# A change to a kernel

A Trainium2 kernel in raw Bass. Each change is traced through the code before it is run; then its result is given, and at the end why.

## The inputs

From the reference program:

~~~python
D_MODEL = 1024
BATCH = 1
SEQ = 512
DEPTH = 2
GRID_W = 64
CTX_LEN = 256
CONV_W = 1024
CONV_K = 3
N_HEADS = 8
N_KV_HEADS = 2
HEAD_DIM = 128
GROUP = N_HEADS // N_KV_HEADS
Q_BLOCK = 128
ROPE_THETA = 10000.0
ROPE_AXIS_DIM = HEAD_DIM // 2
ROPE_PAIRS = ROPE_AXIS_DIM // 2
ATTN_SCALE = HEAD_DIM ** -0.5
GLA_HEADS = 4
GLA_DK = D_MODEL // 2
GLA_DV = D_MODEL
GLA_DKH = GLA_DK // GLA_HEADS
GLA_DVH = GLA_DV // GLA_HEADS
GLA_RANK = 16
GLA_TAU = 16.0
GLA_CHUNK = 64
N_BRANCH = 3
EPS = 1e-6
IN_SPLITS = (CONV_W, CONV_W, CONV_W, CONV_W,
             N_HEADS * HEAD_DIM, N_KV_HEADS * HEAD_DIM, N_KV_HEADS * HEAD_DIM,
             N_HEADS * HEAD_DIM,
             GLA_DK, GLA_DK, GLA_DV, GLA_RANK, GLA_RANK, GLA_DV,
             N_BRANCH * D_MODEL)
IN_WIDTH = sum(IN_SPLITS)
DEPTH_2 = 1
HEAD_DIM_2 = 64
A_HEADS = 4
A_VDIM = 2 * HEAD_DIM_2
B_HEADS = 8
B_KV_HEADS = 2
B_WINDOW = 128
C_HEADS = 8
C_KV_HEADS = 2
CMP_BLOCK = 32
CMP_STRIDE = 16
CMP_HIDDEN = 256
def setup_inputs(seed=0):
    out = dict(first_inputs(seed))
    for name, value in second_inputs(seed + 1).items():
        if name != "x":
            out[name + "_2"] = value
    return out
def setup_inputs(seed=0):
    import zlib
    import numpy as np
    out = dict(_drawn_inputs(seed))
    spreads = {}
    factors = {'g_post': 3.087,
     'q_norm_g': 8.0,
     'k_norm_g': 8.0,
     'b_decay_fwd': 8.0,
     'b_decay_bwd': 8.0,
     'gla_norm_g': 7.551,
     'b_gate': 8.0,
     'sinks_2': 50.693,
     'qk_gain_2': 3.066,
     'diff_subln_2': 4.12}
    for name, (base, spread) in spreads.items():
        noise = np.random.default_rng([zlib.crc32(name.encode()), seed]).standard_normal(out[name].shape)
        drawn = base * np.exp(spread * noise) if base else spread * noise
        out[name] = __import__('jax').numpy.asarray(drawn.astype(out[name].dtype))
    for name, factor in factors.items():
        out[name] = (out[name] * factor).astype(out[name].dtype)
    return out
~~~

## The kernel

This version passes the check below. Parts that the changes do not touch are left out, as marked.

~~~python
from contextlib import ExitStack, contextmanager
import numpy as np
import concourse.bass as bass
from concourse import mybir
F32 = mybir.dt.float32
F32R = mybir.dt.float32r
ACT = mybir.ActivationFunctionType
ALU = mybir.AluOpType
AX = mybir.AxisListType
ds = bass.ds
P = 128
D = 1024
KT = D // P
LAT, CTX = 512, 256
ALL = LAT + CTX
LT, CT = LAT // P, CTX // P
NT = LT + CT
DEPTH = 2
HEADS, HD = 8, 128
# ... lines 20 to 36 left out
AQ, AK, AV = 0, 512, 1024
BQ = 1536
BK = BQ + 512
BV = BK + 128
CQ2 = BV + 128
CKV = CQ2 + 512
# ... lines 43 to 47 left out
FF = 4096
R_BADA, R_GPRE, R_GPOST, R_CONV, R_GLAG, R_BG, R_QG, R_KG, R_C = 0, 24, 32, 40, 64, 66, 90, 91, 92
# ... lines 50 to 60 stand in the diff
def constants():
    i = np.arange(P)
    c = {"ident": np.eye(P), "ones": np.ones((P, P)), "blk": (i[:, None] // 64 == i[None] // 64),
# ... lines 64 to 121 left out
        self.eng, self.sem, self.base, self.k = eng, sem, 0, 0
# ... lines 123 to 125 left out
    def settle(self):
        self.eng.wait_ge(self.sem, self.base + self.k)
    @contextmanager
    def loop(self, i, n, per):
        start = self.base + self.k
        self.base, self.k = start + i * per, 0
        yield
        assert self.k == per, (self.k, per)
        self.base, self.k = start + n * per, 0
class Turns:
    def __init__(self, size):
        self.size, self.k, self.add = size, 0, 0
# ... lines 138 to 148 left out
    def loop(self, i, n, per):
        assert per % self.size == 0, per
        start = self.k
        self.add = i * (per // self.size)
        yield
        assert self.k == start + per, (self.k - start, per)
        self.k, self.add = start + n * per, 0
N_INPUTS = 3 + 10 * DEPTH + 5
def two_blocks(nc, a, out, stop=None):
    ctx = ExitStack()
    with ctx:
        def sb(name, shape):
            return ctx.enter_context(nc.sbuf_tensor(name, shape, F32))
        def sem(name):
            return ctx.enter_context(nc.semaphore(name))
# ... lines 164 to 178 left out
        xT = sb_twins("xT", [P, KT, ALL])
        hT = sb_twins("hT", [P, KT, ALL])
        con = sb("con", [P, C_COLS])
        par = [sb(f"par{l}", [P, R_ROWS]) for l in range(DEPTH)]
        par2 = sb("par2", [P, S_ROWS])
        mods = sb("mods", [P, DEPTH * 24, 2])
        scale1 = sb("scale1", [P, KT, 2])
        gpost = sb("gpost", [P, KT, 2])
# ... lines 187 to 215 left out
        ident, ones, blk, anti, rot = (const(n) for n in ("ident", "ones", "blk", "anti", "rot"))
# ... lines 217 to 224 left out
        sqb = take(2, ALL, at=base)
        rs = take(ALL)
# ... lines 227 to 255 left out
        gla = take(2, NT, P)
# ... lines 257 to 298 left out
        tk = take(2, LAT, at=4096)
# ... lines 300 to 321 left out
        hP = parts(xT[:], hT[:])
        yP, accP = parts(roundA, y), parts(roundA, acc)
        y2P = parts(round2, y2)
        h3P = parts(h3, hT[:])
        x_dram = nc.dram_tensor("x_kept", [P, KT, ALL], F32).ap()
# ... lines 327 to 329 left out
        def bank(b, n=512):
            return ps[:, b * 512:b * 512 + n]
        def pair(s, n=ALL):
            return ps[:, s * 1024:s * 1024 + n]
        gE = bank(2, 9 * P).rearrange("p (c m) -> p c m", c=9)
        kturn, s_new = ps[:, 4 * 512 + P:4 * 512 + 2 * P], ps[:, 7 * 512 + DV:8 * 512]
        w_landed = [sem(f"w_landed{s}") for s in range(RING)]
# ... lines 337 to 345 stand in the diff
        x_turned, par_turned = sem("x_turned"), sem("par_turned")
        sq_ready, sq_used, ms_done, rs_ready = sem("sq_ready"), sem("sq_used"), sem("ms_done"), sem("rs_ready")
# ... lines 348 to 364 left out
        in2, tab2_turned, rows_done, rows_kept = sem("in2"), sem("tab2_turned"), sem("rows_done"), sem("rows_kept")
# ... lines 366 to 374 left out
        for kind, g, subs in (("A", 0, ("c0", "c1")), ("B", 0, ("b",)), ("B", 1, ("b",)),
                              ("C", 0, ("sel", "win", "cmp")), ("C", 1, ("sel", "win", "cmp"))):
            for qt in range(LT):
                for sub in subs:
                    lo = max(qt - 1, 0) * P if kind == "B" else 0
# ... lines 380 to 382 left out
                    heads2.append(dict(kind=kind, g=g, qt=qt, sub=sub, lo=lo, w=w, turn=tn,
                                       end=qt == LT - 1 and sub == subs[-1]))
# ... lines 385 to 387 left out
        def mm(o, l, r, first, last):
            return nc.tensor.matmul(o, l, r, start=first, stop=last)
        def row(buf, j, lo=0, hi=None):
            if isinstance(j, int):
                return buf[:, j, lo:hi]
            return buf[:, ds(j, 1), lo:hi].rearrange("p a n -> p (a n)")
# ... lines 394 to 397 left out
        def spans(n):
            return [(0, LAT)] + ([(LAT, ALL)] if n == ALL else [])
# ... lines 400 to 442 left out
        def _(sp):
            tiles = Turns(RING)
            def load(src, kt=KT, m=P):
                if not (isinstance(tiles.number(), int) and tiles.number() < RING):
                    sp.wait_ge(w_used, tiles.number() + 1 - RING)
                v = src.rearrange("(k p) m -> p k m", p=P)
                s = tiles.slot()
                for h in (64, 0):
                    sp.dma_start(ring[h:h + 64, s, 0:kt, 0:m], v[h:h + 64]).then_inc(w_landed[s], 16)
                tiles.next()
            def rows(dst, r, src, c0=0):
# ... lines 454 to 460 left out
            for l in range(DEPTH):
# ... lines 462 to 471 left out
                rows(dst, R_C + 8, as_rows(a["c_ctx"]))
            rows(tab[2], S_GAIN, a["qk_gain_2"][0])
            rows(tab[2], S_GAIN, a["qk_gain_2"][0], c0=64)
# ... lines 475 to 486 stand in the diff
                    load(src[:, ds(c + o, P)])
            for l in range(DEPTH):
                w = a["w_in"][l]
                n = ALL if l == 0 else LAT
# ... lines 491 to 497 stand in the diff
                def load_mod(s, src):
# ... lines 499 to 501 left out
                def conv(i, mods_of=None):
                    for s, c in enumerate((CZ, CC, CX, CB)):
                        load(w[:, i * P + c:i * P + c + P] if isinstance(i, int) else w[:, ds(i * P + c, P)])
                        if mods_of:
                            if not isinstance(i, int) or i > 0:
                                sp.wait_ge(mod_used, i * 4 + (s - 3))
                            else:
                                sp.wait_ge(phase, 3 * phases_to("branch2_0"))
# ... lines 510 to 515 left out
                def branch(b, src, before):
                    for f in range(KT):
                        load(src[:, f * P:(f + 1) * P])
                        if f == 3:
                            sp.wait_ge(phase, 3 * phases_to(before))
# ... lines 521 to 525 left out
                load(w[:, CK:CK + P])
# ... lines 527 to 533 stand in the diff
                        load(w[:, CQ + (h + 1) * P:CQ + (h + 2) * P])
                    load(w[:, CMG + D + h * P:CMG + D + (h + 1) * P])
                    load(w[:, CZA + h * P:CZA + (h + 1) * P])
# ... lines 537 to 553 left out
                else:
                    with sp.Fori(0, KT) as i, tiles.loop(i, KT, 4):
                        conv(i)
# ... lines 557 to 574 stand in the diff
                sp.wait_ge(w_used, tiles.number() + 1 - RING)
# ... lines 576 to 582 left out
            with sp.Fori(0, 4) as i, tiles.loop(i, 4, 4):
                load(w[:, ds(i * P + AQ, P)])
# ... lines 585 to 591 stand in the diff
                    sp.dma_start(wb[:, k], bass.AP(r.tensor, r.offset, [[1, P], [1, LAT]])).then_inc(bias_in, 16)
            for b in range(3):
                wbr = a["w_branch_2"][0, b]
                with sp.Fori(0, KT // 2) as i, tiles.loop(i, KT // 2, 4):
                    for s in range(2):
# ... lines 597 to 600 left out
                        else:
# ... lines 602 to 605 left out
                                    .then_inc(w_landed[tiles.slot()], 16)
# ... lines 607 to 613 stand in the diff
                    load(a["w_up_2"][0][:, ds(i * 512 + s * P, P)])
            with sp.Fori(0, 4) as i, tiles.loop(i, 4, 8):
# ... lines 616 to 623 left out
        def _(pool):
            tiles, splits = Turns(RING), Turns(RING)
            v = nc.gpsimd
            def split(kt=KT, m=P):
# ... lines 628 to 631 left out
                hi = rounded_tile(h)[:, 0:kt, 0:m]
                v.tensor_tensor(hi, raw, ones[:, 0:m].unsqueeze(1).to_broadcast([P, kt, m]), ALU.mult).then_inc(w_rounded, 1)
# ... lines 634 to 666 left out
        def _(pe):
            tiles, uses, splits = Turns(RING), Turns(2), Turns(RING)
            ends = [0]
            norms = [0]
            def phase_end(name):
                pe.drain().then_inc(phase, 1)
                ends[0] += 3
                pe.wait_ge(phase, ends[0])
                return name == stop
            def all_read():
                for s in range(2):
                    pe.wait_ge(pair_free[s], uses.uses_of(s))
            def begin_tile():
                pe.wait_ge(w_split, splits.number() + 1)
# ... lines 681 to 696 left out
            def turned_tile(src, n=ALL, kt=KT, m=P, rows=None, between={}):
                w, s = begin_tile()
# ... lines 699 to 705 stand in the diff
                                extra()
                end_tile(last)
            def token_tile(nt=NT, m=P):
                w, s = begin_tile()
                for t in range(nt):
                    for k in range(KT):
                        last = product_of_parts(pair(s, 1024)[:, t * m:(t + 1) * m],
                                                [x[:, k, t * P:(t + 1) * P] for x in hP], [z[:, k, 0:m] for z in w],
                                                k == 0, k == KT - 1)
                end_tile(last)
            def two_token_tiles(nt, between={}):
                assert splits.slot() == tiles.slot()
                pe.wait_ge(w_split, splits.number() + 2)
# ... lines 719 to 724 left out
                for t in range(nt):
# ... lines 726 to 733 left out
                    for extra in between.get(t, ()):
                        extra()
                last.then_inc(w_used, 2)
# ... lines 737 to 749 stand in the diff
                nc.tensor.transpose(bank(4 + j, n), tab[j][0:n, :], ident[0:n, 0:n]).then_inc(par_turned, 1)
            for f in range(KT):
                pe.wait_ge(pair_free[uses.slot()], uses.earlier())
                for t in range(NT):
                    last = nc.tensor.transpose(pair(uses.slot())[:, t * P:(t + 1) * P],
                                               y_in[:, t, f * P:(f + 1) * P], ident)
                last.then_inc(x_turned, 1)
# ... lines 757 to 768 stand in the diff
                n = ALL if l == 0 else LAT
                qu = QU[l]
                if l == 0:
                    mean_square(ALL)
                    pe.wait_ge(cond_ready, DEPTH)
# ... lines 774 to 783 left out
                    if phase_end("ada0"):
# ... lines 785 to 792 stand in the diff
                        if cond is None:
# ... lines 794 to 806 left out
                def rotate(c, src, free=None):
                    pe.wait_ge(qn_ready, c + 1)
# ... lines 809 to 815 stand in the diff
                                     4: [lambda: rotate(nb + 2, qT[:, 0])]})
                def step(h):
                    kv, last_head = h // 4, h + 1 == HEADS
# ... lines 819 to 822 left out
                    def scores(t):
# ... lines 824 to 827 left out
                        if t < LT:
                            mm(bank(6), qs, kT[:, kv, 0:LAT], True, True)
                            mm(bank(7, CTX), qs, kT[:, kv, LAT:ALL], True, True).then_inc(scores_done, 1)
                        else:
                            mm(bank(6, CTX), qs, kT[:, kv, LAT:ALL], True, True).then_inc(scores_done, 1)
# ... lines 833 to 850 left out
                    for t in range(qu):
                        before, after = table[t]
# ... lines 853 to 993 left out
                else:
                    with pe.Fori(0, KT) as i, tiles.loop(i, KT, 4), uses.loop(i, KT, 4), splits.loop(i, KT, 4):
                        conv(i, None)
                if phase_end(f"conv{l}"):
                    return
# ... lines 999 to 1014 stand in the diff
                pe.wait_ge(rs2_ready, c)
                mm(bank(3, n), m, n2sq[:, 0:n], True, True).then_inc(ms2_done, 1)
# ... lines 1017 to 1038 stand in the diff
                nc.tensor.transpose(bank(6 + kv, 16), posrow[0:16, kv], ident[0:16, 0:16]).then_inc(tab2_turned, 1)
            if phase_end("kv2"):
# ... lines 1041 to 1046 left out
            for kv, w1 in enumerate((w1k, w1v)):
                pe.wait_ge(hid_ready, kv + 1)
# ... lines 1049 to 1144 left out
            for b in range(3):
                with pe.Fori(0, KT // 2) as i, tiles.loop(i, KT // 2, 4), uses.loop(i, KT // 2, 4), splits.loop(i, KT // 2, 4):
                    for s in range(2):
                        turned_tile(hP, LAT)
                        pe.wait_ge(part_lo, parts_made[0])
# ... lines 1150 to 1168 stand in the diff
                for _ in range(2):
                    pe.wait_ge(pair_free[uses.slot()], uses.earlier())
# ... lines 1171 to 1189 left out
        def _(act):
            tiles, uses = Turns(RING), Turns(2)
            own = Steps(act, act_own)
            ends, norms = [0], [0]
            def do(o, i, f, **kw):
                return nc.scalar.activation(o, i, f, **kw)
            def phase_end(name):
                act.drain().then_inc(phase, 1)
                ends[0] += 3
                act.wait_ge(phase, ends[0])
                return name == stop
            def product():
                act.wait_ge(w_used, tiles.number() + 1)
                return uses.slot()
            def release(ins):
                ins.then_inc(pair_free[uses.slot()], 1)
                skip()
            def skip(n=1):
                for _ in range(n):
                    tiles.next()
                    uses.next()
            def last_read():
                k = uses.k - 1
                act.wait_ge(pair_free[k % 2], k // 2 + 1 + uses.add)
            def inverse_root(dst, lnbuf, src, count, sem_read=None):
                ins = do(lnbuf, src, ACT.Ln, scale=1.0 / count, bias=eps)
                if sem_read is None:
                    own(ins)
                    own.settle()
                else:
# ... lines 1220 to 1245 stand in the diff
            for f in range(KT):
                act.wait_ge(x_turned, f + 1)
                do(xT[:, f, :], pair(uses.slot()), ACT.Copy).then_inc(pair_free[uses.slot()], 1)
# ... lines 1249 to 1255 left out
            def keep_gate(b, f, src, n):
                act.wait_ge(gate_kept, 16 * gates_out[0])
                act.wait_ge(zz_done, z_out[0])
                do(stage[:, 0:n], src, ACT.Tanh, scale=0.5, bias=col(half_bg, b * KT + f)).then_inc(gate_tanh, 1)
# ... lines 1260 to 1262 left out
            for l in range(DEPTH):
                n = ALL if l == 0 else LAT
                qu = QU[l]
                if l == 0:
                    for k in range(DEPTH):
                        act.wait_ge(cond_ready, k)
                        do(cond_t, par[k][:, R_C:R_C + 16], ACT.Tanh, scale=0.5).then_inc(cond_tanh, 1)
                    squares(xT, ALL)
                    skip(16)
# ... lines 1272 to 1281 stand in the diff
                        src = pair(uses.slot(), (hi - lo) * 256)
                        release(do(dst[:, lo:hi], src.rearrange("p (t m) -> p t m", m=256), ACT.Copy))
                def square_tile(c, m):
                    p = product()
                    act.wait_ge(qms_done, c)
                    do(qsq[:, 0:m], pair(p, m), ACT.Square).then_inc(qsq_ready, 1)
# ... lines 1288 to 1415 left out
                with act.Fori(0, KT) as i, tiles.loop(i, KT, 4), uses.loop(i, KT, 4):
                    p = product()
                    last_read()
                    do(tha[:, 0:n], pair(p, n), ACT.Tanh, scale=0.5).then_inc(z_tanh, 1)
                    skip()
                    p = product()
                    do(bcopy[:, 0:n], pair(p, n), ACT.Copy).then_inc(pair_free[p], 1)
# ... lines 1423 to 1425 left out
                branch(n)
# ... lines 1427 to 1450 stand in the diff
            nc.scalar.dma_start(rows_dram[12:20], brow[12:20, 0]).then_inc(rows_kept, 16)
            act.wait_ge(rows_kept, 48)
            for kv, (w1, w2) in enumerate(((w1k, w2k), (w1v, w2v))):
                nc.scalar.dma_start(w1, a["cmp_w1_2"][0, kv].rearrange("(j p) h -> p j h", p=P)).then_inc(w1_in, 16)
                nc.scalar.dma_start(posrow[0:16, kv], a["cmp_pos_2"][0, kv].rearrange("(j r) d -> j (r d)", r=2)).then_inc(w1_in, 16)
                for h in (0, 64)[:2 - kv]:
                    nc.scalar.dma_start(w2[:, :, h:h + 64], a["cmp_w2_2"][0, kv].rearrange("(k p) d -> p k d", p=P)).then_inc(w1_in, 16)
            def square2(c, src, n=LAT):
                act.wait_ge(ms2_done, c)
                do(n2sq[:, 0:n], src, ACT.Square).then_inc(sq2_ready, 1)
# ... lines 1461 to 1470 left out
            def normed2(c):
                p = product()
                square2(c, bank(2 * p))
                release(keep(c, bank(2 * p)))
                root2(c, 64)
            def two_out(*dst):
                product()
                tiles.next()
# ... lines 1479 to 1493 stand in the diff
            for kv in range(2):
                act.wait_ge(tab2_turned, kv + 1)
# ... lines 1496 to 1498 left out
            for kv in range(2):
                act.wait_ge(hid_done, kv + 1)
                do(hx[:, 2 * kv, 0:124], bank(6 - 2 * kv, 124), ACT.Copy).then_inc(hx_ready, 1)
                act.wait_ge(gelu_arg, kv + 1)
                do(hx[:, 2 * kv + 1, 0:124], hx[:, 2 * kv + 1, 0:124], ACT.Tanh, scale=GELU).then_inc(gelu_tanh, 1)
# ... lines 1504 to 1510 left out
            with act.Fori(0, 4) as i, tiles.loop(i, 4, 4), uses.loop(i, 4, 4), own.loop(i, 4, 2 * LT + 5):
# ... lines 1512 to 1515 left out
                def exp(n):
# ... lines 1517 to 1519 left out
                    before = [x["turn"] for x in heads2[:max(n - 2, 0)] if x["turn"] is not None] if n >= 4 else []
                    if n >= 4 and heads2[n - 4]["turn"] is not None and heads2[n - 3]["turn"] is not None:
                        before = before[:-1]
# ... lines 1523 to 1528 left out
                def copy(n):
# ... lines 1530 to 1536 left out
                    if u["sub"] == "cmp":
                        ins = do(pTcmp[0:NB2, q0:q0 + P], bank(4 + tn % 2)[0:NB2, 0:P], ACT.Copy)
                    else:
                        k0, k1 = u["lo"] // P, u["lo"] // P + u["w"] // P
                        ins = do(pT2[:, int(u["sub"] == "win"), k0:k1, q0:q0 + P],
# ... lines 1542 to 1559 left out
            for b in range(3):
                with act.Fori(0, KT // 2) as i, tiles.loop(i, KT // 2, 4), uses.loop(i, KT // 2, 4):
                    for s in range(2):
                        p = product()
                        last_read()
                        release(do(tha2, bank(2 * p), ACT.Tanh, scale=0.5))
                        skip()
# ... lines 1567 to 1579 stand in the diff
                    last_read()
# ... lines 1581 to 1588 left out
            for t in range(LT):
                act.wait_ge(out_turned, t + 1)
                do(ob[:, t], pair(uses.slot(), 1024), ACT.Copy).then_inc(out_copied, 1)
# ... lines 1592 to 1594 left out
        def _(dve):
            tiles, uses = Turns(RING), Turns(2)
            own = Steps(dve, dve_own)
            ends, norms = [0], [0]
            v = nc.vector
            def phase_end(name):
                dve.drain().then_inc(phase, 1)
                ends[0] += 3
                dve.wait_ge(phase, ends[0])
                return name == stop
            def stt(o, a0, s, a1, op0, op1):
                return v.scalar_tensor_tensor(out=o, in0=a0, scalar=s, in1=a1, op0=op0, op1=op1)
            def product():
                dve.wait_ge(w_used, tiles.number() + 1)
                return uses.slot()
            def release(ins):
                ins.then_inc(pair_free[uses.slot()], 1)
                skip()
            def skip(n=1):
                for _ in range(n):
                    tiles.next()
                    uses.next()
            def all_read():
                for s in range(2):
                    dve.wait_ge(pair_free[s], uses.uses_of(s))
            def last_read():
                k = uses.k - 1
                dve.wait_ge(pair_free[k % 2], k // 2 + 1 + uses.add)
            parts_made, normed, z_out = [0], [0], [0]
            def keep_rest(dst, src, n):
                for f in range(src.shape[1]):
                    parts_made[0] += 1
# ... lines 1627 to 1639 stand in the diff
                uses.next()
            if phase_end("load"):
                return
            def branch(b, l, n):
                keep_rest(yP, y, n)
                o = BRANCH_AT[b] + 3 * l
                for f in range(KT):
# ... lines 1647 to 1655 left out
                    else:
                        stt(dst, tmp[:, 0:n], 0.5, dst, ALU.mult, ALU.add).then_inc(acc_made, 1)
                dve.wait_ge(acc_made, KT * (o + 1))
            for l in range(DEPTH):
# ... lines 1660 to 1663 left out
                modl = mods[:, 24 * l:24 * l + 24]
# ... lines 1665 to 1686 left out
                if l == 0 and phase_end("ada0"):
                    return
# ... lines 1689 to 1705 stand in the diff
                    stt(dst[:, 0:m], pair(s, m), g, qrs[:, 0:m], ALU.mult, ALU.mult).then_inc(pair_free[s], 1)
                    skip()
                    last_read()
                    v.tensor_tensor(rope_t, dst[:, 0:LAT], cos, ALU.mult).then_inc(qn_ready, 1)
                def rotate_tile(c, dst):
# ... lines 1711 to 1714 left out
                    v.tensor_tensor(dst[:, 0:LAT], rope_t, rope_s, ALU.add).then_inc(q_ready, 1)
# ... lines 1716 to 1883 left out
                with dve.Fori(0, KT) as i, tiles.loop(i, KT, 4), uses.loop(i, KT, 4), own.loop(i, KT, 4 * ns):
# ... lines 1885 to 1893 left out
                    for at, o, w in stretches:
                        ins = v.tensor_tensor(conv_u[:, at + 1:at + 1 + w], bcopy[:, o:o + w], pair(p)[:, o:o + w], ALU.mult)
# ... lines 1896 to 1904 left out
                    stt(tmp[:, 0:n], tmp[:, 0:n], 0.5, conv_t[:, 0:n], ALU.mult, ALU.mult).then_inc(pair_free[p], 1)
# ... lines 1906 to 1908 left out
                    v.tensor_tensor(row(y, i, 0, n), tmp[:, 0:n], pair(p, n), ALU.mult).then_inc(pair_free[p], 1)
                    skip()
                    if l == 0:
                        dve.wait_ge(mod_used, i * 4 + 4)
                        v.tensor_copy(mods[:, ds(i * 4 + 16, 4)], bank(6, 8).rearrange("p (a b) -> p a b", a=4)).then_inc(mod_read, 1)
# ... lines 1914 to 1921 left out
                if phase_end(f"branch0_{l}"):
# ... lines 1923 to 1946 stand in the diff
            v.memset(relb[BUCKETS:BUCKETS + 1], NEG).then_inc(relb_ready, 1)
# ... lines 1948 to 1953 left out
            for k in range(2):
                own(v.tensor_tensor(lamp, lamb[:, 128 * k:128 * k + 64], lamb[:, 128 * k + 64:128 * k + 128], ALU.mult))
                own.settle()
# ... lines 1957 to 1964 stand in the diff
            def gain(g):
                return par2[:, S_GAIN + g:S_GAIN + g + 1]
# ... lines 1967 to 1978 left out
            for kv in range(2):
                for g in range(2):
                    dve.wait_ge(tk_twice, 2 * kv + g + 1)
                    for r in range(2):
# ... lines 1983 to 1985 left out
                        ins = v.tensor_tensor(tpos[half, kv, g * NB2:(g + 1) * NB2], win,
# ... lines 1987 to 2106 left out
            dve.wait_ge(x_back, 48)
            with dve.Fori(0, 2) as i, tiles.loop(i, 2, 4), uses.loop(i, 2, 4):
                for s in range(4):
# ... lines 2110 to 2120 stand in the diff
                    dve.wait_ge(relu_ready, i * 4 + s + 1)
                    release(v.tensor_tensor(row(U, i * 4 + s), rl, bank(2 * p), ALU.mult))
# ... lines 2123 to 2152 left out
~~~

## The check

Each version is built for the chip and then run in the instruction-level simulator with its race detector on. The run must end, and the outputs must be finite and agree with the reference within bounds. A version can fail by a data race, a semaphore race, a deadlock, NaN or inf, wrong values, a read of memory that it has not written, or a refusal by the build. The simulator fills memory that was never written with NaN and refuses most reads of bytes that still belong to an earlier tile.

## Change 1, to the kernel above

~~~diff
--- before.py
+++ after.py
@@ -50,11 +50,11 @@
 R_ROWS = 108
 LAM0 = 0.8 - 0.6
 GELU = float(np.sqrt(2 / np.pi))
-PHASES1 = ["load", "ada0"] + [f"{p}{l}" for l in range(DEPTH)
-                              for p in ("norm", "attn", "branch1_", "gla", "branch2_", "conv", "branch0_", "out", "post")]
-N_PHASES1 = len(PHASES1)
+PHASES = ["load", "ada0"] + [f"{p}{l}" for l in range(DEPTH)
+                             for p in ("attn", "branch1_", "gla", "branch2_", "conv", "branch0_")] \
+    + ["kv2", "cmp", "heads", "branches2", "up", "down", "end"]
 def phases_to(name):
-    return PHASES1.index(name) + 1
+    return PHASES.index(name) + 1
 S_GAIN, S_SUB, S_MIX, S_MLP = 0, 8, 9, 17
 S_ROWS = 25
 RING = 4
@@ -337,9 +337,9 @@
         w_used = sem("w_used")
         w_rounded, w_split = sem("w_rounded"), sem("w_split")
         part_hi, part_lo = sem("part_hi"), sem("part_lo")
-        h_ready, h_hi, h_lo = sem("h_ready"), sem("h_hi"), sem("h_lo")
+        h_ready, h_scaled, h_hi, h_lo = sem("h_ready"), sem("h_scaled"), sem("h_hi"), sem("h_lo")
         mod_landed, mod_used = [sem(f"mod_landed{s}") for s in range(4)], sem("mod_used")
-        x_kept, x_back = sem("x_kept"), sem("x_back")
+        x_kept, x_back, x_new = [sem(f"x_kept{h}") for h in range(2)], sem("x_back"), sem("x_new")
         pair_free = [sem(f"pair_free{s}") for s in range(2)]
         phase, inputs_in, out_done = sem("phase"), sem("inputs_in"), sem("out_done")
         act_own, dve_own = sem("act_own"), sem("dve_own")
@@ -475,12 +475,15 @@
             rows(tab[2], S_SUB, a["diff_subln_2"])
             rows(tab[2], S_MIX, as_rows(a["norm_mix_2"][0]))
             rows(tab[2], S_MLP, as_rows(a["norm_mlp_2"][0]))
-            def keep_x(phases, n):
-                sp.wait_ge(phase, 3 * phases)
-                sp.dma_start(x_dram[:, :, 0:n], xT[:, :, 0:n]).then_inc(x_kept, 16)
-            def bring_x(phases, n, kept):
-                sp.wait_ge(phase, 3 * phases)
-                sp.wait_ge(x_kept, 16 * kept)
+            def keep_x(n, rows=None):
+                for h in range(2):
+                    if rows is not None:
+                        sp.wait_ge(x_new, rows + 4 * h + 4)
+                    sp.dma_start(x_dram[:, 4 * h:4 * h + 4, 0:n], xT[:, 4 * h:4 * h + 4, 0:n]).then_inc(x_kept[h], 16)
+            def bring_x(before, n, kept):
+                sp.wait_ge(phase, 3 * phases_to(before))
+                for h in range(2):
+                    sp.wait_ge(x_kept[h], 16 * kept)
                 sp.dma_start(xT[:, :, 0:n], x_dram[:, :, 0:n]).then_inc(x_back, 16)
             def load_two(src, c):
                 for o in ((P, 0) if tiles.slot() == 3 else (0, P)):
@@ -491,7 +494,8 @@
                 if l == 0:
                     for s in range(4):
                         load(a["w_ada"][0][:, s * P:(s + 1) * P])
-                    keep_x(1, ALL)
+                    sp.wait_ge(phase, 3 * phases_to("load"))
+                    keep_x(ALL)
                     with sp.Fori(0, 3) as i, tiles.loop(i, 3, 4):
                         for s in range(4):
                             load(a["w_ada"][0][:, ds(i * 512 + (4 + s) * P, P)])
@@ -527,7 +531,7 @@
                 load(w[:, CK + P:CK + 2 * P])
                 load(w[:, CQ:CQ + P])
                 if l == 1:
-                    keep_x(phases_to("post0"), ALL)
+                    keep_x(ALL, 0)
                 load_two(w, CV)
                 for h in range(HEADS):
                     if h + 1 < HEADS:
@@ -557,18 +561,18 @@
                 branch(0, a["w_br_conv"][l], f"conv{l}")
                 for s in range(8):
                     if s == 4:
-                        bring_x(phases_to(f"branch0_{l}"), ALL, l + 1)
+                        bring_x(f"branch0_{l}", ALL, l + 1)
                     load(a["w_out"][l][:, s * P:(s + 1) * P])
             w = a["w_in_2"][0]
-            for c in range(4):
-                load(w[:, AV + c * P:AV + (c + 1) * P])
-            sp.wait_ge(phase, 3 * N_PHASES1)
+            for c in (CKV, CKV + P, AV, AV + P):
+                load(w[:, c:c + P])
+            sp.wait_ge(x_new, KT + 1)
             sp.dma_start(con2, a["con2"]).then_inc(in2, 16)
             sp.dma_start(relb[0:BUCKETS], a["rel_bias_2"]).then_inc(in2, 16)
             sp.dma_start(lamb, a["diff_lambda_2"][0].rearrange("(o a) b -> o (a b)", o=1).to_broadcast([P, 256])).then_inc(in2, 16)
             sp.dma_start(sinkb, a["sinks_2"].to_broadcast([P, 8])).then_inc(in2, 16)
-            keep_x(N_PHASES1, LAT)
-            for c in (BV, CKV + 3 * P, BK, CKV, CKV + P, CKV + 2 * P, CKV + 4 * P, CKV + 5 * P):
+            keep_x(LAT, KT)
+            for c in (AV + 2 * P, AV + 3 * P, BV, CKV + 3 * P, BK, CKV + 2 * P, CKV + 4 * P, CKV + 5 * P):
                 load(w[:, c:c + P])
             load(w[:, CG:CG + 24], m=24)
             def load_halves(c, i):
@@ -585,7 +589,7 @@
                 load(w[:, ds(i * P + AK, P)])
                 load_halves(BQ, i)
                 load_halves(CQ2, i)
-                sp.wait_ge(phase, 3 * (N_PHASES1 + 3))
+                sp.wait_ge(phase, 3 * phases_to("cmp"))
                 sp.wait_ge(scores2, i * NS2)
                 for k in (4, 3, 2, 1, 0):
                     r = rows_dram[ds(i + 4 * k, 1), 0:LAT]
@@ -607,7 +611,7 @@
                             tiles.next()
             for s in range(8):
                 if s == 4:
-                    bring_x(N_PHASES1 + 5, LAT, 3)
+                    bring_x("branches2", LAT, 3)
                 load(a["w_out_2"][0][:, s * P:(s + 1) * P])
             with sp.Fori(0, 8) as i, tiles.loop(i, 8, 4):
                 for s in range(4):
@@ -699,7 +703,7 @@
                 for lo, hi in spans(n):
                     for k in range(kt):
                         if rows is not None and lo == 0:
-                            pe.wait_ge(part_lo, rows + k + 1)
+                            pe.wait_ge(rows[0], rows[1] + k + 1)
                         last = tile_step(w, s, src, k, lo, hi, kt, m)
                         if lo == 0:
                             for extra in between.get(k, ()):
@@ -737,13 +741,24 @@
                 for _ in range(2):
                     tiles.next()
                     splits.next()
+            parts_made, made_h = [0], [0]
+            def square_sum(f, n):
+                pe.wait_ge(sq_ready, norms[0] * KT + f + 1)
+                for lo, hi in spans(n):
+                    last = mm(bank(4, 1024)[:, lo:hi], ones, sqb[:, f % 2, lo:hi], f == 0, f == KT - 1)
+                last.then_inc(sq_used, 1)
+                if f == KT - 1:
+                    norms[0] += 1
             def mean_square(n):
                 for f in range(KT):
-                    pe.wait_ge(sq_ready, norms[0] * KT + f + 1)
-                    for lo, hi in spans(n):
-                        last = mm(bank(4, 1024)[:, lo:hi], ones, sqb[:, f % 2, lo:hi], f == 0, f == KT - 1)
-                    last.then_inc(sq_used, 1)
-                norms[0] += 1
+                    square_sum(f, n)
+            def summed_tiles(src, n):
+                parts_made[0] += KT
+                for f in range(KT):
+                    turned_tile(src, n, rows=(part_lo, parts_made[0] - KT))
+                    if f:
+                        square_sum(f - 1, n)
+                square_sum(KT - 1, n)
             pe.wait_ge(inputs_in, 16 * N_INPUTS)
             for j in range(3):
                 n = N_ROWS[j]
@@ -757,12 +772,11 @@
                 uses.next()
             if phase_end("load"):
                 return
-            parts_made = [0]
             def branch(n):
                 parts_made[0] += KT
                 with pe.Fori(0, 2) as i, tiles.loop(i, 2, 4), uses.loop(i, 2, 4), splits.loop(i, 2, 4):
                     for _ in range(4):
-                        turned_tile(yP, n, rows=parts_made[0] - KT)
+                        turned_tile(yP, n, rows=(part_lo, parts_made[0] - KT))
             gates_out, z_out = [0], [0]
             fills = []
             for l in range(DEPTH):
@@ -785,8 +799,6 @@
                         return
                 else:
                     mean_square(ALL)
-                if phase_end(f"norm{l}"):
-                    return
                 def conv(i, cond):
                     for s in range(4):
                         turned_tile(hP, n)
@@ -809,7 +821,8 @@
                     pe.wait_ge(*(free or (qms_read, c + 1)))
                     mm(bank(4), rot, src[:, 0:LAT], True, True).then_inc(rot_done, 1)
                 nb = NORMED * l
-                turned_tile(hP)
+                turned_tile(hP, rows=(h_lo, made_h[0]))
+                made_h[0] += KT
                 turned_tile(hP, between={3: [lambda: norm_mm(nb, ALL)]})
                 turned_tile(hP, n, between={1: [lambda: rotate(nb, kT[:, 0])], 3: [lambda: norm_mm(nb + 1, ALL)]})
                 two_token_tiles(NT, {0: [lambda: rotate(nb + 1, kT[:, 1])], 1: [lambda: norm_mm(nb + 2, n)],
@@ -999,16 +1012,7 @@
                 branch(n)
                 if phase_end(f"branch0_{l}"):
                     return
-                parts_made[0] += KT
-                pe.wait_ge(part_lo, parts_made[0])
-                with pe.Fori(0, 2) as i, tiles.loop(i, 2, 4), uses.loop(i, 2, 4), splits.loop(i, 2, 4):
-                    for _ in range(4):
-                        turned_tile(accP, n)
-                if phase_end(f"out{l}"):
-                    return
-                mean_square(n)
-                if phase_end(f"post{l}"):
-                    return
+                summed_tiles(accP, n)
             norms2, turn_base = [0], [0]
             def block_norm_mm(c, m, n=LAT):
                 pe.wait_ge(sq2_ready, c + 1)
@@ -1017,22 +1021,23 @@
             mean_square(LAT)
             pe.wait_ge(in2, 64)
             pe.wait_ge(relb_ready, 1)
+            all_read()
             for w_ in range(2):
                 for lo, hi in ((0, 512), (512, TOE)):
                     last = mm(pair(w_)[0:20, lo:hi], relb[0:BUCKETS + 1, 0:20], onehot[0:BUCKETS + 1, w_, lo:hi], True, True)
             last.then_inc(rows_mm, 1)
-            if phase_end("norm2"):
-                return
+            pe.wait_ge(rows_done, 2)
+            turned_tile(hP, LAT, rows=(h_lo, made_h[0]))
+            made_h[0] += KT
+            turned_tile(hP, LAT)
             for _ in range(3):
                 two_token_tiles(LT)
             turned_tile(hP, LAT)
-            block_norm_mm(0, blk)
-            for _ in range(3):
-                turned_tile(hP, LAT)
-            block_norm_mm(1, blk)
+            turned_tile(hP, LAT, between={1: [lambda: block_norm_mm(0, blk)]})
+            turned_tile(hP, LAT, between={1: [lambda: block_norm_mm(1, blk)]})
             turned_tile(hP, LAT)
+            token_tile(LT)
             block_norm_mm(2, blk)
-            token_tile(LT)
             token_tile(LT, m=24)
             pe.wait_ge(w1_in, 16 * 7)
             for kv in range(2):
@@ -1150,19 +1155,10 @@
                         turned_tile([x[:, 4 * b:4 * b + 4] for x in y2P], LAT, kt=4)
             if phase_end("branches2"):
                 return
-            parts_made[0] += KT
-            pe.wait_ge(part_lo, parts_made[0])
-            with pe.Fori(0, 2) as i, tiles.loop(i, 2, 4), uses.loop(i, 2, 4), splits.loop(i, 2, 4):
-                for _ in range(4):
-                    turned_tile(accP, LAT)
-            if phase_end("out2"):
-                return
-            mean_square(LAT)
-            if phase_end("norm3"):
-                return
+            summed_tiles(accP, LAT)
             with pe.Fori(0, 8) as i, tiles.loop(i, 8, 4), uses.loop(i, 8, 4), splits.loop(i, 8, 4):
                 for _ in range(4):
-                    turned_tile(h3P, LAT)
+                    turned_tile(h3P, LAT, rows=(h_lo, made_h[0]))
             if phase_end("up"):
                 return
             with pe.Fori(0, 4) as i, tiles.loop(i, 4, 8), uses.loop(i, 4, 2):
@@ -1220,26 +1216,45 @@
                     ins.then_inc(sem_read[0], 1)
                     act.wait_ge(*sem_read)
                 return do(dst, lnbuf, ACT.Exp, scale=-0.5)
-            def squares(src, n):
-                for f in range(KT):
-                    c = norms[0] * KT + f
-                    if f >= 2:
-                        act.wait_ge(sq_used, c - 1)
-                    do(sqb[:, f % 2, 0:n], src[:, f, 0:n], ACT.Square).then_inc(sq_ready, 1)
+            rows_in, kept = [0], [0]
+            def square_row(f, src, dst_n):
+                c = norms[0] * KT + f
+                if f >= 2:
+                    act.wait_ge(sq_used, c - 1)
+                do(sqb[:, f % 2, 0:dst_n], src, ACT.Square).then_inc(sq_ready, 1)
+            def root_of_squares(n):
                 norms[0] += 1
                 act.wait_ge(sq_used, norms[0] * KT)
                 inverse_root(rs[:, 0:n], lnb[:, 0:n], bank(4, n), D).then_inc(rs_ready, 1)
+            def squares(src, n, new=False):
+                for f in range(KT):
+                    if new:
+                        rows_in[0] += 1
+                        act.wait_ge(x_new, rows_in[0])
+                    square_row(f, src[:, f, 0:n], n)
+                root_of_squares(n)
             parts_made, normed = [0], [0]
             def round_rows(dst, src, n):
                 for f in range(src.shape[1]):
                     do(dst[0][:, f, 0:n], src[:, f, 0:n], ACT.Copy).then_inc(part_hi, 1)
-            def round_input(dst, n, kept):
-                if kept:
-                    act.wait_ge(x_kept, 16 * kept)
+            def round_input(dst, n, keeps=True):
+                kept[0] += keeps
                 for f in range(KT):
                     normed[0] += 1
                     act.wait_ge(h_ready, normed[0])
+                    if keeps:
+                        act.wait_ge(x_kept[f // 4], 16 * kept[0])
                     do(dst[:, f, 0:n], hT[:, f, 0:n], ACT.Copy).then_inc(h_hi, 1)
+            def scale_input(l):
+                kept[0] += 1
+                for f in range(KT):
+                    act.wait_ge(h_scaled, KT * l + f + 1)
+                    for k, (lo, hi) in enumerate(spans(ALL)):
+                        own(do(hT[:, f, lo:hi], hT[:, f, lo:hi], ACT.Identity, scale=scale1[:, f, k:k + 1],
+                               bias=mods[:, 24 * l + f, k:k + 1]))
+                    act.wait_ge(x_kept[f // 4], 16 * kept[0])
+                    own.settle()
+                    do(hP[0][:, f], hT[:, f], ACT.Copy).then_inc(h_hi, 1)
             for j in range(3):
                 act.wait_ge(par_turned, j + 1)
                 own(do((par + [par2])[j][:, 0:N_ROWS[j]], bank(4 + j, N_ROWS[j]), ACT.Copy))
@@ -1272,10 +1287,8 @@
                     if phase_end("ada0"):
                         return
                 else:
-                    squares(xT, ALL)
-                round_input(hP[0], ALL, l + 1)
-                if phase_end(f"norm{l}"):
-                    return
+                    squares(xT, ALL, new=True)
+                scale_input(l)
                 def copy_values(dst):
                     product()
                     for lo, hi in ((0, LT), (LT, NT)):
@@ -1427,24 +1440,18 @@
                 if phase_end(f"branch0_{l}"):
                     return
                 round_rows(accP, acc, n)
-                with act.Fori(0, 2) as i, tiles.loop(i, 2, 4), uses.loop(i, 2, 4):
-                    for s in range(4):
-                        p = product()
-                        release(do(row(y, i * 4 + s, 0, n), pair(p, n), ACT.Copy))
-                if phase_end(f"out{l}"):
-                    return
-                squares(y, n)
-                if phase_end(f"post{l}"):
-                    return
-            squares(xT, LAT)
+                for f in range(KT):
+                    p = product()
+                    square_row(f, pair(p, n), n)
+                    release(do(y[:, f, 0:n], pair(p, n), ACT.Copy))
+                root_of_squares(n)
+            squares(xT, LAT, new=True)
             act.wait_ge(rows_mm, 1)
             for w_ in range(2):
                 do(brow[0:20, w_, 0:TOE], pair(w_)[0:20, 0:TOE], ACT.Copy).then_inc(rows_done, 1)
             act.wait_ge(lam_sum, 2)
             own(do(lam[:, 2:4], lam[:, 0:2], ACT.Exp))
-            round_input(hP[0], LAT, 3)
-            if phase_end("norm2"):
-                return
+            round_input(hP[0], LAT)
             act.wait_ge(rows_done, 2)
             nc.scalar.dma_start(rows_dram[0:4], brow[0:4, 0]).then_inc(rows_kept, 16)
             nc.scalar.dma_start(rows_dram[4:12], brow[4:12, 1]).then_inc(rows_kept, 16)
@@ -1479,15 +1486,14 @@
                 src = pair(uses.slot(), 1024).rearrange("p (t a m) -> p a t m", a=2, m=P)
                 own(do(dst[0], src[:, 0], ACT.Copy))
                 release(do(dst[1], src[:, 1], ACT.Copy))
+            for kv in range(2):
+                p = product()
+                release(do(tk[:, kv], bank(2 * p), ACT.Copy))
             two_out(vA[:, :, 0:P], vA[:, :, P:2 * P])
             two_out(vA[:, :, 2 * P:3 * P], vA[:, :, 3 * P:4 * P])
             two_out(vB, vS)
-            normed2(0)
-            for kv in range(2):
-                p = product()
-                release(do(tk[:, kv], bank(2 * p), ACT.Copy))
-            normed2(1)
-            normed2(2)
+            for c in range(3):
+                normed2(c)
             tokens_out(vW)
             p = product()
             release(do(gates, bank(2 * p, 96).rearrange("p (t m) -> p t m", m=24), ACT.Tanh, scale=0.5))
@@ -1567,13 +1573,12 @@
             if phase_end("branches2"):
                 return
             round_rows(accP, acc, LAT)
-            skip(8)
-            if phase_end("out2"):
-                return
-            squares(xT, LAT)
-            round_input(h3P[0], LAT, 0)
-            if phase_end("norm3"):
-                return
+            for f in range(KT):
+                skip()
+                last_read()
+                square_row(f, xT[:, f, 0:LAT], LAT)
+            root_of_squares(LAT)
+            round_input(h3P[0], LAT, False)
             with act.Fori(0, 8) as i, tiles.loop(i, 8, 4), uses.loop(i, 8, 4):
                 for _ in range(4):
                     p = product()
@@ -1627,13 +1632,11 @@
                     dve.wait_ge(part_hi, parts_made[0])
                     v.tensor_tensor(dst[1][:, f, 0:n], src[:, f, 0:n], dst[0][:, f, 0:n].bitcast(F32),
                                     ALU.subtract).then_inc(part_lo, 1)
-            def input_ready(ins):
-                ins.then_inc(h_ready, 1)
-                normed[0] += 1
             def input_rest(dst, f, n):
-                k = normed[0] // KT * KT + f + 1 if normed[0] % KT else normed[0] - KT + f + 1
-                dve.wait_ge(h_hi, k)
-                own(v.tensor_tensor(dst[1][:, f, 0:n], hT[:, f, 0:n], dst[0][:, f, 0:n].bitcast(F32), ALU.subtract))
+                dve.wait_ge(h_hi, normed[0] + f + 1)
+                v.tensor_tensor(dst[1][:, f, 0:n], hT[:, f, 0:n], dst[0][:, f, 0:n].bitcast(F32), ALU.subtract).then_inc(h_lo, 1)
+                if f == KT - 1:
+                    normed[0] += KT
             own(v.memset(consts, EPS))
             own(v.memset(onec, 1.0))
             for _ in range(KT):
@@ -1689,17 +1692,10 @@
                 norms[0] += 1
                 dve.wait_ge(rs_ready, norms[0])
                 for f in range(KT):
-                    own(v.tensor_tensor(hT[:, f], xT[:, f], rs, ALU.mult))
-                    own.settle()
-                    for k, (lo, hi) in enumerate(spans(ALL)):
-                        ins = v.tensor_scalar(hT[:, f, lo:hi], hT[:, f, lo:hi], scale1[:, f, k:k + 1],
-                                              modl[:, f, k:k + 1], ALU.mult, ALU.add)
-                        (own if k == 0 else input_ready)(ins)
+                    v.tensor_tensor(hT[:, f], xT[:, f], rs, ALU.mult).then_inc(h_scaled, 1)
                     if f:
                         input_rest(hP, f - 1, ALL)
                 input_rest(hP, KT - 1, ALL)
-                if phase_end(f"norm{l}"):
-                    return
                 def norm_tile(c, dst, g, m):
                     s = uses.slot()
                     dve.wait_ge(qrs_ready, c + 1)
@@ -1923,24 +1919,25 @@
                     return
                 keep_rest(accP, acc, n)
                 skip(8)
-                if phase_end(f"out{l}"):
-                    return
                 norms[0] += 1
                 dve.wait_ge(rs_ready, norms[0])
                 dve.wait_ge(x_back, 16 * (l + 1))
+                all_read()
                 for f in range(KT):
                     own(v.tensor_tensor(y[:, f, 0:n], y[:, f, 0:n], rs[:, 0:n], ALU.mult))
                     own.settle()
                     for k, (lo, hi) in enumerate(spans(n)):
-                        own(stt(xT[:, f, lo:hi], y[:, f, lo:hi], gpost[:, f, k:k + 1], xT[:, f, lo:hi], ALU.mult, ALU.add))
-                if phase_end(f"post{l}"):
-                    return
+                        ins = stt(xT[:, f, lo:hi], y[:, f, lo:hi], gpost[:, f, k:k + 1], xT[:, f, lo:hi], ALU.mult, ALU.add)
+                        if hi < n:
+                            own(ins)
+                        else:
+                            ins.then_inc(x_new, 1)
             def normed_h(g0, dst):
                 norms[0] += 1
                 dve.wait_ge(rs_ready, norms[0])
                 for f in range(KT):
-                    input_ready(stt(hT[:, f, 0:LAT], xT[:, f, 0:LAT], par2[:, g0 + f:g0 + f + 1], rs[:, 0:LAT],
-                                    ALU.mult, ALU.mult))
+                    stt(hT[:, f, 0:LAT], xT[:, f, 0:LAT], par2[:, g0 + f:g0 + f + 1], rs[:, 0:LAT],
+                        ALU.mult, ALU.mult).then_inc(h_ready, 1)
                     if f:
                         input_rest(dst, f - 1, LAT)
                 input_rest(dst, KT - 1, LAT)
@@ -1957,8 +1954,6 @@
                 v.tensor_reduce(lam[:, k:k + 1], lamp, AX.X, ALU.add).then_inc(lam_sum, 1)
                 dve.wait_ge(lam_sum, k + 1)
             normed_h(S_MIX, hP)
-            if phase_end("norm2"):
-                return
             def normed_tile(c, dst, gain):
                 dve.wait_ge(rs2_ready, c + 1)
                 stt(dst, n2raw, gain, n2rs, ALU.mult, ALU.mult).then_inc(n2_ready, 1)
@@ -2110,11 +2105,7 @@
                     product()
                     add_at[0] = i * 4 + s
                     release(residual())
-            if phase_end("out2"):
-                return
             normed_h(S_MLP, h3P)
-            if phase_end("norm3"):
-                return
             with dve.Fori(0, 8) as i, tiles.loop(i, 8, 4), uses.loop(i, 8, 4):
                 for s in range(4):
                     p = product()
~~~

### Trace

1. Hunks, in order.
- PHASES loses norm/out/post and gains the block-two names.
- Semaphores `h_scaled`, `x_new` and a pair `x_kept[h]` appear.
- SP: `keep_x` in halves, gated by `x_new`; `bring_x` by phase name.
- SP: layer-0 keep after "load"; layer-1 keep gated by `x_new`.
- SP: w_in_2 order becomes CKV, CKV+P, AV, AV+P, then eight more, then CG; con2, relb, lamb, sinkb are gated by `x_new` 9.
- SP: later waits use names.
- PE: `rows` becomes a (semaphore, base) pair; `square_sum` and `summed_tiles` use banks 4-5 beside the pairs in banks 0-3.
- PE: norm, out and post phases go; the block-two projection sequence is rewritten.
- ACT: `square_row`, `root_of_squares`, `scale_input`, `round_input`; squares read PSUM; the output order changes.
- DVE: scale and shift go to ACT; `input_rest` posts `h_lo`; post posts `x_new`; phases go.

2. Normalisation counts. DVE posts `h_scaled` 1..8 in layer 0 and 9..16 in layer 1; ACT waits `KT * l + f + 1`, so 1, 4, 8, then 9, 12, 16. `h_hi` rises by 8 for each of four norms; DVE waits `normed[0] + f + 1`, and `normed` moves by 8 only at f = 7. `h_ready` now comes only from `normed_h`, 1..8 then 9..16, as ACT's `normed` counts. PE's `h_lo` bases are 0, 8, 16, 24. The counts agree.

3. Does ACT overwrite x before it is kept? `hP[0]` is xT. ACT waits `x_kept[f // 4]` at 16, 32, 48 before its copy. SP issues the keeps at `x_new` 4 and 8 for layer 1, and at 12 and 16 for block two. A half has one keep in flight: `bring_x` waits for both halves in between. `own.settle()` stands between the in-place Identity and the Copy that reads it. These close.

4. Post-layer sums. PE runs tile 0, tile 1, sum 0, tile 2, sum 1, up to tile 7, sum 6, sum 7. ACT's square f waits `sq_used` at norms·8 + f − 1, meaning sum f−2 is done; for f = 2 that is sum 0, which follows tile 1. PE's tile 2 needs use 0 freed, by ACT's y copy of row 0, which waits on nothing later. No cycle. Sums are in banks 4-5, products in 0-3. DVE's `all_read()` and `rs_ready` follow the y copies. Whether sqb shares bytes with roundA or acc, now live together, is in omitted lines; so is where con2 lies relative to y.

5. Is rs rewritten too early? ACT's next root follows eight squares, the last behind `x_new` 8 (or 16), which follows DVE's last multiply by rs. Closed.

6. Block-two row table. PE calls `all_read()` before writing pairs 0 and 1, then waits `rows_done` 2 before a projection overwrites them. SP has issued con2 by then: PE waits `in2` 64 before its `all_read()`, and `x_new` 9 is posted by DVE. This also closes.

7. Do four engines agree on the number of weight tiles in the block-two projections?
- SP: `for c in (CKV, CKV + P, AV, AV + P)` gives 4, the second list gives 8, CG gives 1. Total 13.
- ACT: tk 2, `two_out` three times 6, `for c in range(3): normed2(c)` 3, `tokens_out(vW)` 1, gates 1. Total 13.
- PE before: 3 two-token calls 6; one turned tile, a loop of three, one more, 5; two token tiles 2. Total 13.
- PE after: two new turned tiles 2; two-token 6; then the kept `turned_tile(hP, LAT)` 1, the two with `between` 2, and the kept `turned_tile(hP, LAT)` after them 1; token tiles 2. Total 14.

8. Is that a misread of the hunk? The hunk's new side has 23 lines in its header. Counting the printed lines with both kept `turned_tile(hP, LAT)` gives 23, and the old side gives 22. PE really consumes one tile more.

9. The indices from the start of the section:

| index | SP loads | PE does | ACT takes |
|---|---|---|---|
| 8 | BK | turned | normed2(0) |
| 9 | CKV+2P | turned, norm 0 within | normed2(1) |
| 10 | CKV+4P | turned, norm 1 within | normed2(2) |
| 11 | CKV+5P | turned | tokens vW |
| 12 | CG (m=24) | token, m=128 | gates |
| 13 | first heads tile AQ | token, m=24 | first heads output |

Tile 11 has the wrong layout for vW, and tile 12 is laid out at 128 columns per block instead of 24. Both are wrong values, but finite as far as the lines show, since the ring columns held earlier weights.

10. Does the surplus stop at once? Tile 13 waits for `w_split` of the 14th tile. SP can load AQ before its wait for phase "cmp", so Pool can split it and PE can reach phase "kv2". From there PE is one tile and one pair use ahead of SP, Pool, ACT and DVE. Any PE `all_read()` now asks for 14 uses, 7 per slot, while ACT has freed 13 of them, slot 1 only 6 times. Whether the cmp section has such a call is in omitted lines.

11. And if no such call is met? `begin_tile` has `pe.wait_ge(w_split, splits.number() + 1)`. Loads and splits total N. The remaining PE loops keep their old per-iteration counts and PE began them one ahead, so its last tile waits for N + 1. SP has no tile left, so that wait never ends; PE never posts the remaining work and ACT and DVE wait on it. In the heads loop SP itself waits for `scores2` and phase "cmp", which gives earlier places to stall too. No printed consumer restores the count.

12. Other outcomes. Wrong vW and gates would show only in a finished run, and the run cannot finish. A race from the skewed pair slots is possible: the pair_free handshake remains consistent by use number, yet consumers take another tile's product. A builder assertion on slots (`assert splits.slot() == tiles.slot()`) still holds, as PE advances both.

13. Weighing. The normalisation handshakes, x keeps and sums close on printed lines. The certain fault is the fourteenth PE tile against thirteen loads and thirteen consumers. It leaves a PE wait with no increment to meet it, at the latest at the final tile. The forecast is a hang, with a race or wrong values as lesser possibilities.

Verdict before the run: it deadlocks (chance of passing: 4 in 100).

### Result

The version produced NaN or inf.

~~~text
NonfiniteError: dt.float32@ps_set:[[4096, 128], [1, 512]]_acted has 8128 nonfinite elements, 12.40234375%
~~~

## Trying a fix

Step 7 found the slip, fourteen PE tiles against thirteen loads. The message counts 8128 nonfinite elements in a 128 by 512 PSUM operand marked `acted`, likely a later product or score read out of step, as in step 9. The repair drops the fourth `turned_tile(hP, LAT)`.

~~~diff
--- before.py
+++ after.py
@@ -1036,5 +1036,4 @@
             turned_tile(hP, LAT, between={1: [lambda: block_norm_mm(0, blk)]})
             turned_tile(hP, LAT, between={1: [lambda: block_norm_mm(1, blk)]})
-            turned_tile(hP, LAT)
             token_tile(LT)
             block_norm_mm(2, blk)
~~~

PE then takes 2 + 6 + 3 + 2 = 13 tiles over ten pair uses, as SP and ACT do. Tile 11 becomes the vW token tile and tile 12 the 24-column gates tile; norm 2 still follows its square. The patch adds no wait or space. The message does not name the instruction, so a second source of nonfinite values, likely in a left-out buffer overlap, remains the main risk. Chance of passing: 72 in 100.

The patched version passed the check.

The run confirms the count: without the surplus `turned_tile(hP, LAT)` the same check passes, so the patch cures the fault and gives up nothing of change 1 (not run on a chip). It does not show which instruction made the nonfinite values; the cause's "likely a later product or score read out of step" guessed at left-out lines. The printed lines show no other place to mend.

## Why change 1 failed

The rule that decides the case: the tile sequence is matched by position alone, so in every section the loader, PE and the consumers must advance by the same number of tiles, and tile by tile PE must apply the form that the loader and consumer expect. Before the change all of them counted 13 here. The handshakes carry counts and no identity, so a surplus tile takes the next weight without complaint. The phase ends do not compare tile counts either.

Neither the message nor the printed lines show which instruction first makes a nonfinite value.

A chip would be harmed too: the code gives it the wrong operands, and, if nothing stalls PE sooner, the last PE tile that waits on `w_split` would wait for a split that nobody makes. That hang was not run.

The trace in hindsight. Steps 7 to 9 found the surplus tile, and their counts hold. Step 10 mistook tiles for pair uses: in this section a two-token call takes two tiles but one pair use, as `two_out` releases one, so PE takes 11 pair uses and ACT frees 10, not 14 and 13. Step 11 put the endless wait at PE's last tile and gave loads and splits one total. The last PE loop printed, after phase "up", advances `tiles` and `uses` but not `splits`, so the endless wait comes before that loop's tiles. Step 13 went wrong in ranking: "It leaves a PE wait with no increment to meet it, at the latest at the final tile" allows a late hang, yet the step makes it the forecast without asking what the check would meet before it. Step 10 had already shown that PE could pass the surplus tile and reach phase "kv2", so the sequence could run on with wrong operands, and the check stopped at nonfinite values.

Step 9 said "Both are wrong values, but finite as far as the lines show" and looked only at vW and gates. It did not follow the first heads tile, which its own table shows out of step, into the next nonlinear steps, and step 12 listed no NaN at all. Step 12 also set value faults aside because "the run cannot finish", although the check can stop a run before it finishes. The heads loop on ACT, printed only in part, was a reason to ask. The exact source was not provable from the printed lines, but a count fault that corrupts values before its final wait should have weakened the forecast of a hang.

To carry over. When projection tiles are reordered across queues, count the tiles of loader, PE and consumer for that section. If they differ, follow the shifted operands through the next nonlinear steps before placing the failure at the final unmet wait.
